# A change to a kernel

A Trainium2 kernel in raw Bass. Each change is traced through the code before it is run; then its result is given, and at the end why.

## The inputs

From the reference program:

~~~python
D_MODEL = 1024
BATCH = 1
SEQ = 512
DEPTH = 2
DEC_BATCH = 1
DEC_SEQ = 64
PAST_LEN = 512
CHUNK = 64
N_A_LAYERS = DEPTH // 2
N_B_LAYERS = DEPTH - N_A_LAYERS
M_HEADS = 8
M_DV = D_MODEL // M_HEADS
M_DK = M_DV // 2
M_IN = 2 * M_HEADS * M_DK + 2 * D_MODEL + 2 * M_HEADS
A_HEADS = 8
A_DH = D_MODEL // (2 * A_HEADS)
N_BUCKETS = 32
MAX_DISTANCE = 128
Q_BLOCK = 128
D_FF = -(-8 * D_MODEL // (3 * 256)) * 256
EPS = 1e-6
NEG_BIG = -1e30
kernel_name = 'yoco_mlstm_diffattn_stream_step'
_drawn_inputs = setup_inputs
def setup_inputs(seed: int = 0) -> dict:
    key = jax.random.key(seed)
    ks = jax.random.split(key, 40)
    def nrm(k, shape, scale):
        return jax.random.normal(k, shape, jnp.float32) * scale
    def gain(k, shape):
        return 1.0 + nrm(k, shape, 0.02)
    fan = D_MODEL ** -0.5
    b_in = nrm(ks[12], (N_A_LAYERS, M_HEADS), 0.1)
    b_f = jnp.linspace(3.0, 6.0, M_HEADS, dtype=jnp.float32)[None, :] + nrm(ks[13], (N_A_LAYERS, M_HEADS), 0.1)
    return {
        'x_prompt': nrm(ks[0], (BATCH, SEQ, D_MODEL), 1.0),
        'x_sample': nrm(ks[1], (DEC_BATCH, DEC_SEQ, D_MODEL), 1.0),
        'c_prompt': nrm(ks[2], (BATCH, D_MODEL), 1.0),
        'c_sample': nrm(ks[3], (DEC_BATCH, D_MODEL), 1.0),
        'state_mlstm_C': nrm(ks[4], (N_A_LAYERS, DEC_BATCH, M_HEADS, M_DK, M_DV), 0.1),
        'state_mlstm_n': nrm(ks[5], (N_A_LAYERS, DEC_BATCH, M_HEADS, M_DK), 0.1),
        'state_mlstm_m': jax.random.uniform(ks[6], (N_A_LAYERS, DEC_BATCH, M_HEADS), jnp.float32, 0.0, 2.0),
        'cache_k': nrm(ks[7], (DEC_BATCH, PAST_LEN, A_HEADS, 2, A_DH), 1.0),
        'cache_v': nrm(ks[8], (DEC_BATCH, PAST_LEN, A_HEADS, 2 * A_DH), 1.0),
        'ada_w': nrm(ks[9], (DEPTH, D_MODEL, 6 * D_MODEL), 0.5 * fan),
        'ada_b': nrm(ks[10], (DEPTH, 6 * D_MODEL), 0.02),
        'norm_g': gain(ks[11], (DEPTH, 2, D_MODEL)),
        'mlstm_w_in': nrm(ks[14], (N_A_LAYERS, D_MODEL, M_IN), fan),
        'mlstm_b_gates': jnp.concatenate([b_in, b_f], axis=-1),
        'mlstm_head_g': gain(ks[15], (N_A_LAYERS, M_HEADS, M_DV)),
        'mlstm_w_out': nrm(ks[16], (N_A_LAYERS, D_MODEL, D_MODEL), fan),
        'kv_norm_g': gain(ks[17], (D_MODEL,)),
        'w_k': nrm(ks[18], (D_MODEL, D_MODEL), fan),
        'w_v': nrm(ks[19], (D_MODEL, D_MODEL), fan),
        'k_norm_g': gain(ks[20], (A_DH,)),
        'attn_w_q': nrm(ks[21], (N_B_LAYERS, D_MODEL, D_MODEL), fan),
        'q_norm_g': gain(ks[22], (N_B_LAYERS, A_DH)),
        'attn_lambda': nrm(ks[23], (N_B_LAYERS, 4, A_DH), 0.1),
        'attn_head_g': gain(ks[24], (N_B_LAYERS, 2 * A_DH)),
        'attn_w_o': nrm(ks[25], (N_B_LAYERS, D_MODEL, D_MODEL), fan),
        'rel_bias': nrm(ks[26], (N_BUCKETS, A_HEADS), 0.5),
        'ffn_w_gate': nrm(ks[27], (DEPTH, D_MODEL, D_FF), fan),
        'ffn_w_up': nrm(ks[28], (DEPTH, D_MODEL, D_FF), fan),
        'ffn_w_down': nrm(ks[29], (DEPTH, D_FF, D_MODEL), D_FF ** -0.5),
    }
def setup_inputs(seed=0):
    import zlib
    import numpy as np
    out = dict(_drawn_inputs(seed))
    spreads = {}
    factors = {'mlstm_head_g': 8.0,
     'kv_norm_g': 2.85,
     'k_norm_g': 2.943,
     'q_norm_g': 8.0,
     'attn_head_g': 99.202,
     'cache_v': 35.438}
    for name, (base, spread) in spreads.items():
        noise = np.random.default_rng([zlib.crc32(name.encode()), seed]).standard_normal(out[name].shape)
        drawn = base * np.exp(spread * noise) if base else spread * noise
        out[name] = __import__('jax').numpy.asarray(drawn.astype(out[name].dtype))
    for name, factor in factors.items():
        out[name] = (out[name] * factor).astype(out[name].dtype)
    return out
~~~

## The kernel

This version passes the check below. Parts that the changes do not touch are left out, as marked.

~~~python
import math
from contextlib import ExitStack
import numpy as np
import concourse.bass as bass
from concourse import mybir
F32 = mybir.dt.float32
F32R = mybir.dt.float32r
ALU = mybir.AluOpType
ACT = mybir.ActivationFunctionType
AX = mybir.AxisListType
P = 128
D = 1024
KT = D // P
TP, TS = 512, 64
T = TP + TS
HT = T // 2
PH = TP - HT
TW = T + 2
TT = 5
H = 8
DK = 64
F = 2816
FT = F // P
FH = FT // 2
PAST = 512
EPS = 1e-6
NEG = -1e30
LINE = 704
# ... lines 29 to 31 left out
FFN_HALF = 2 * FH + KT
U_AK = U_FFN0 + 2 * FFN_HALF
U_AV, U_AQ, U_AO = U_AK + 8, U_AK + 16, U_AK + 24
# ... lines 35 to 43 left out
ADA_QUADS = 48
C_ID, C_MEAN, C_BLK, C_HEAD, C_OHC, C_CAUSAL, C_SEL2, C_ONE = 0, 128, 256, 384, 512, 576, 704, 768
NCONST = 776
# ... lines 47 to 53 stand in the diff
SPLIT3 = ((0, 0), (0, 1), (1, 0))
class Steps:
    def __init__(self, eng, sem):
        self.eng, self.sem, self.n, self.turns = eng, sem, 0, 0
# ... lines 58 to 60 left out
    def wait(self, but=0):
        self.eng.wait_ge(self.sem, self.turns + (self.n - but))
def loop(eng, count, body, steps=None, per_turn=0):
    if count == 1:
        body(0)
        return
    start = steps.n if steps else 0
    with eng.Fori(0, count) as i:
        if steps:
            steps.turns = i * per_turn
        body(i)
    if steps:
        assert steps.n - start == per_turn, (steps.n - start, per_turn)
        steps.n, steps.turns = start + per_turn * count, 0
def build(nc, x_in, cond, consts, small, oh_line, table, w_stream, w_down, ada_w, c0n_in, kcache, vcache,
          line_dram, y_out, cp_out, cs_out, m_out, k_out, vp_out, vs_out):
    with ExitStack() as ctx:
        sem = lambda name: ctx.enter_context(nc.semaphore(name))
        psum = ctx.enter_context(nc.psum_tensor("psum", [P, 8, 512], F32))
        base = -(-nc.sbuf_base // 32) * 32
        top = [base]
        def at(name, shape, offset, dt=F32):
            return nc.alloc_sbuf_tensor_at(name, shape, dt, offset=offset)
        def new(name, shape, dt=F32):
            off = top[0]
            top[0] += -(-int(np.prod(shape[1:])) * 4 // 32) * 32
            return at(name, shape, off, dt)
        half_act = KT * TW * 4
        arena = top[0]
        top[0] += 2 * FH * T * 4
        buf_at = [top[0], top[0] + 2 * half_act]
# ... lines 92 to 94 left out
        w_parts = [[new(f"w_{part}{s}", [P, FH, P], F32R) for part in ("hi", "lo")] for s in range(2)]
        raw_at = arena + 2 * FH * T * 4 + 4 * half_act + KT * T * 4
        tail_at = [raw_at + (n * FH + KT) * P * 4 for n in range(6)]
        ring_at = top[0]
        ada_ring = new("ada_ring", [P, 2, KT, P])
        cst = new("cst", [P, NCONST])
        sml = new("sml", [P, NSMALL])
        mod = new("mod", [P, 12 * KT, 2])
        gain = new("gain", [P, 4, KT, 2])
        rstd = new("rstd", [P, T])
        tmp = new("tmp", [P, 6, T])
# ... lines 106 to 118 left out
        off = buf_at[1] + half_act + LINE * 4 + 32
# ... lines 120 to 123 left out
        off = arena
# ... lines 125 to 131 left out
        c_sb = [at(f"c_sb{n}", [P, 2, 129], tail_at[n]) for n in range(3)]
        cs_sb = [at(f"cs_sb{n}", [P, 2, 129], tail_at[4 + n]) for n in range(2)]
        hid = [at(f"hid_{part}", [P, FH, T], arena + i * FH * T * 4, F32R) for i, part in enumerate(("hi", "lo"))]
        kt_sb = at("kt_sb", [P, H, T], arena)
        v_sb = at("v_sb", [P, TT, D], arena + H * T * 4)
# ... lines 137 to 152 stand in the diff
        cs_tiles = [cst[:, C_HEAD:C_HEAD + P].rearrange("p (k c) -> p k c", c=32),
                    cst[:, C_MEAN + 32:C_MEAN + P].rearrange("p (k c) -> p k c", c=32),
                    cs_last[:, :].unsqueeze(1)]
        cs_col = lambda k: cs_tiles[0][:, k, :] if k < 4 else cs_tiles[1][:, k - 4, :] if k < 7 else cs_last[:, :]
        mean_sq = cst[:, C_MEAN:C_MEAN + 1].broadcast_to([P, P])
# ... lines 158 to 171 left out
        hi_split, lo_split = sem("hi_split"), sem("lo_split")
        unit_done = sem("unit_done")
        evac = [sem(f"evac{s}") for s in range(2)]
        v_tail = sem("v_tail")
        sq_ready, acc_done, ms_ready, ms_read, y0_ready, rstd_ready = (
            sem(n) for n in ("sq_ready", "acc_done", "ms_ready", "ms_read", "y0_ready", "rstd_ready"))
        hi_ready = [sem(f"hi_ready{a}") for a in range(7)]
        lo_ready = [sem(f"lo_ready{a}") for a in range(7)]
# ... lines 180 to 193 left out
        den_read, ssq_ready, z_ready, fy_ready, f_ready, hn_act, hn_dve, turned, vn_ready = (
            sem(n) for n in ("den_read", "ssq_ready", "z_ready", "fy_ready", "f_ready", "hn_act", "hn_dve", "turned", "vn_ready"))
        ksq_ready, kms_ready, ky_ready, kz_ready, k_ready = (
# ... lines 197 to 202 stand in the diff
            sem(n) for n in ("sc_mm", "scored", "exped", "weighted", "at_mm", "at_ready", "av_done"))
        o_out, osq_ready, oms_ready, oz_ready, oy_ready, ov_ready = (
            sem(n) for n in ("o_out", "osq_ready", "oms_ready", "oz_ready", "oy_ready", "ov_ready"))
# ... lines 206 to 225 left out
        EPSC = tiny[:, 170:171]
        qgs, ahg = tiny[:, 168:169], tiny[:, 169:170]
        shift_sb = tiny[:, 172:176].rearrange("p (s g) -> p s g", g=2)
# ... lines 229 to 235 left out
        def wait_evac(eng, u0, i=0):
            if u0 // 2 > 0:
                eng.wait_ge(evac[u0 % 2], i + u0 // 2)
# ... lines 239 to 241 left out
        def _(sp):
            def load_unit(u0, i=0):
                src, blocks = (w_down, FH) if is_down(u0) else (w_stream, KT)
                if u0 >= 2:
                    sp.wait_ge(lo_split, i * 2 + (u0 - 1))
                sp.dma_start(raw[:, u0 % 2, 0:blocks * P], src[i * 2 + stream_index(u0)]).then_inc(raw_in[u0 % 2], 16)
# ... lines 248 to 294 left out
            def load_rows(h):
                if h == 0:
                    sp.wait_ge(rows_stored, 32)
                    sp.wait_ge(line_stored, 16)
                    sp.dma_start(m_out, row(R_MU, TP - 1)).then_inc(m_stored, 16)
                a, p = h % 2, h // 2
                sp.dma_start(dec[:, h, 0:T], line_dram[h, 1:2, 0:T].broadcast_to([P, T])).then_inc(rows_in[h // 4], 16)
                sp.dma_start(qw[a * DK:(a + 1) * DK, p, P:T], line_dram[h, 2:3, P:T].broadcast_to([DK, T - P])).then_inc(rows_in[h // 4], 16)
# ... lines 303 to 335 left out
            for u in range(85, 93):
                load_unit(u)
                spread_line(8 + u - 85)
            def load_head(h):
# ... lines 340 to 348 stand in the diff
                for c in range(2):
                    sp.dma_start(bias_s[c * TS:(c + 1) * TS, s],
# ... lines 351 to 362 stand in the diff
                load_pairs(U_FFN1 + hf * FFN_HALF + 2 * FH, KT // 2)
        @block.gpsimd
        def _(pool):
            steps = Steps(pool, pool_step)
            def split_unit(u0, i=0, parts=None):
                s, n = u0 % 2, (FH if is_down(u0) else KT)
                src = raw[:, s, 0:n * P]
                hi, lo = ((parts or w_parts[s])[part][:, 0:n].rearrange("p k c -> p (k c)") for part in range(2))
                pool.wait_ge(raw_in[s], i * 16 + 16 * (u0 // 2 + 1))
                if u0 >= 2 and parts is None:
                    pool.wait_ge(unit_done, i * 2 + (u0 - 1))
                separate(pool)
                pool.tensor_scalar(hi, src, 1.0, 0.0, ALU.mult, ALU.add).then_inc(hi_split, 1)
                pool.wait_ge(hi_split, i * 2 + (u0 + 1))
                pool.tensor_tensor(lo, src, hi.bitcast(F32), ALU.subtract).then_inc(lo_split, 1)
# ... lines 378 to 387 left out
            pool.memset(c0n[:, :, :, :], 0.0).then_inc(c_zero, 1)
            split_unit(0)
            split_unit(1)
# ... lines 391 to 408 stand in the diff
                    steps.wait()
                    steps(pool.tensor_scalar(t, t, -0.5, 1.5, ALU.mult, ALU.add))
# ... lines 411 to 417 stand in the diff
                split_pairs(U_FFN1 + hf * FFN_HALF, FH)
                split_pairs(U_FFN1 + hf * FFN_HALF + 2 * FH, KT // 2)
        @block.tensor
        def _(pe):
            mm = pe.matmul
            def project(u0, i, parts, nk=KT, shift=0, ready=None, bank=None, k0=0, k1=None, weights=None):
                s = u0 % 2
                weights = weights or w_parts[s]
                b = 2 * s if bank is None else bank
                if k0 == 0:
                    pe.wait_ge(lo_split, i * 2 + (u0 + 1))
                    wait_evac(pe, u0, i)
                for k in range(k0, nk if k1 is None else k1):
                    if ready:
                        pe.wait_ge(ready[0], ready[1] + k)
                    for n, (wp, ap) in enumerate(SPLIT3):
                        for half in range(2):
                            n_cols = HT + 2 * (half and shift)
                            last = mm(psum[:, b + half, 0:n_cols], weights[wp][:, k, :],
                                      parts[ap][:, k, half * HT:half * HT + n_cols],
                                      start=(k == 0 and n == 0), stop=(k == nk - 1 and n == 2))
                if k1 is None:
                    last.then_inc(unit_done, 1)
# ... lines 441 to 446 left out
            def modulate(p):
                for half in range(2):
                    pe.wait_ge(ada_in[half], 16 * (p + 1))
# ... lines 450 to 454 left out
            def project_values(u0, a, tails, ada0=None, between=None):
                parts = act[BUF[a]]
                for nh in range(2):
                    for kp in range(4):
                        u = u0 + 4 * nh + kp
                        s = u % 2
                        pe.wait_ge(lo_split, u + 1)
# ... lines 462 to 619 left out
            def ffn(u0, a, norm, hid0, quads=False):
                for hf in range(2):
                    f = u0 + hf * FFN_HALF
                    project(f, 0, act[BUF[a]], shift=1, ready=(lo_ready[a], 2) if hf == 0 else None)
                    if hf == 0:
                        if norm == N_FFN0:
                            pe.wait_ge(vn_ready, H)
                        else:
                            pe.wait_ge(oz_ready, H)
                            pe.wait_ge(oy_ready, H)
# ... lines 630 to 654 left out
            def head_sums(c0, i=0):
                pe.wait_ge(ksq_ready, i * 2 + (c0 + 1))
                if c0 > 0:
                    pe.wait_ge(ky_ready, i * 2 + c0)
                    pe.wait_ge(kz_ready, i * 2 + c0)
                else:
                    pe.wait_ge(rstd_ready, 3)
                for half in range(2):
                    last = mm(psum[:, 6 + half, 0:HT], cst[:, C_BLK:C_BLK + P], ksq[:, half * HT:(half + 1) * HT],
                              start=True, stop=True)
                last.then_inc(kms_ready, 1)
            def att_scores(g):
                h, qt = divmod(g, 5)
                if qt == 0:
                    pe.wait_ge(stream_in[h % 2], 80 * (h // 2 + 1))
# ... lines 670 to 688 stand in the diff
                last.then_inc(sc_mm, 1)
            project(U_AK, 0, act[1], ready=(lo_ready[A_KV], 1))
            pe.wait_ge(ms_read, 2)
# ... lines 692 to 700 left out
            def key_pair(i):
                project(U_AK + 2, i, act[1])
                head_sums(1, i)
                project(U_AK + 3, i, act[1])
                head_sums(2, i)
            loop(pe, 3, key_pair)
            pe.wait_ge(rcol_ready, 1)
# ... lines 708 to 729 stand in the diff
                        last = pe.transpose(psum[:, 4, kt * P:(kt + 1) * P], p[:, kt * P:(kt + 1) * P], ident)
                else:
                    for kt in range(5):
                        n = P if kt < 4 else TS
                        last = mm(psum[0:n, 4, kt * DK:(kt + 1) * DK], p[:, kt * P:kt * P + n], selr[:, h % 2, :],
                                  start=True, stop=True)
                last.then_inc(at_mm, 1)
            def att_values(g):
                h, qt = divmod(g, 5)
# ... lines 739 to 746 stand in the diff
                                  atr[:, g % 2, kt * P:(kt + 1) * P], start=(kt == 0), stop=(kt == qt))
                else:
# ... lines 749 to 794 stand in the diff
        def _(sa):
            steps = Steps(sa, act_step)
            af = sa.activation
            grp = ((0, 0, TP), (1, TP, T))
# ... lines 799 to 806 left out
            def norm_guess(n):
                sa.wait_ge(ms_read, n + 1 + (n > N_KV))
                af(rstd[:, :], tmp[:, 2, :], ACT.Abs_reciprocal_sqrt).then_inc(y0_ready, 1)
            def shift_hi(a, c):
                af(act[BUF[a]][0][:, :, T:TW], mod[:, c * KT:(c + 1) * KT, :], ACT.Copy).then_inc(hi_ready[a], 1)
            def scaled_hi(a, scale, m0, i=0):
# ... lines 813 to 815 left out
                last.then_inc(hi_ready[a], 1)
# ... lines 817 to 821 left out
            for tile, k0, k1 in ((cs_tiles[0], 0, 4), (cs_tiles[1], 4, 7), (cs_tiles[2], 7, 8)):
                af(tile[:, :, 0:2], cs_in[:, k0:k1, :], ACT.Silu).then_inc(silu_ready, 1)
# ... lines 824 to 829 left out
            for m in range(KT):
# ... lines 831 to 836 left out
                af(act[0][0][:, m, 0:T], xr[:, m, :], ACT.Copy).then_inc(hi_ready[A_IN], 1)
            sa.wait_ge(unit_done, 1)
            af(as2(row(R_IG)), psum[0:H, 0:2, 0:HT], ACT.Identity, bias=sml[0:H, S_BG:S_BG + 1])
            af(as2(row(R_F)), psum[32:32 + H, 0:2, 0:HT], ACT.Identity,
               bias=sml[32:32 + H, S_BG:S_BG + 1]).then_inc(evac[0], 1)
# ... lines 842 to 939 left out
            def hidden(c0, u0):
                def tile(i, first=False):
# ... lines 942 to 949 left out
                    af(hid[0][:, i, :], tmp[:, 5, :], ACT.Copy).then_inc(hhi_ready, 1)
# ... lines 951 to 957 left out
            sa.wait_ge(unit_done, U_FFN0 + FFN_HALF)
# ... lines 959 to 962 left out
            def kq_square(c, u):
                s = u % 2
                kq = kf[:, c % 2, :]
                sa.wait_ge(evac[s], u // 2 + 1)
                if c >= H:
                    for g, c0, c1 in grp:
                        steps(af(kq[:, c0:c1], kq[:, c0:c1], ACT.Identity, bias=shift_sb[:, c % 2, g:g + 1]))
                    steps.wait()
                if c >= 1:
                    sa.wait_ge(kms_ready, c)
                af(ksq[:, :], kq, ACT.Square).then_inc(ksq_ready, 1)
            def kq_guess(c):
                sa.wait_ge(kz_ready, c + 1)
                af(tmp[:, 3, :], tmp[:, 2, :], ACT.Abs_reciprocal_sqrt).then_inc(ky_ready, 1)
# ... lines 977 to 983 left out
            def att_values_out(nh):
                sa.wait_ge(unit_done, U_AV + 4 * nh + 4)
                for tt in (0, 1, 4):
                    r = slice(0, P) if tt < 4 else slice(TS, P)
                    n = P if tt < 4 else TS
                    last = af(v_sb[0:n, tt, 512 * nh:512 * nh + 512], psum[r, tt, :], ACT.Copy, scale=rcol[r, tt:tt + 1])
                    if tt == 1:
                        last.then_inc(evac[0], 2)
                last.then_inc(v_tail, 1)
            sa.wait_ge(rcol_ready, 1)
# ... lines 994 to 1012 stand in the diff
                sa.wait_ge(scored, g + 1)
                if qt < 4:
                    for c in range(2):
                        q = p[:, c * 512:c * 512 + (qt + 1) * P]
# ... lines 1017 to 1020 left out
            def att_by_key(g):
                qt = g % 5
                sa.wait_ge(at_mm, g + 1)
                if g >= 2:
                    sa.wait_ge(av_done, g - 1)
                n = (qt + 1) * P if qt < 4 else 4 * DK
                last = af(atr[:, g % 2, 0:n], psum[:, 4, 0:n], ACT.Copy)
# ... lines 1028 to 1071 stand in the diff
            feed(U_AO, N_FFN1, [(A_FFN1, gain_of(3))])
            norm_guess(N_FFN1)
            sa.wait_ge(kv_stored, 48)
            hidden(2 * FH, U_FFN1)
            sa.wait_ge(unit_done, U_FFN1 + FFN_HALF)
            hidden(3 * FH, U_FFN1 + FFN_HALF)
            d = U_FFN1 + FFN_HALF + 2 * FH
            for m in range(KT):
                sa.wait_ge(evac[(d + m) % 2], (d + m) // 2 + 1)
# ... lines 1081 to 1085 left out
        def _(ve):
# ... lines 1087 to 1089 left out
            tt_, ts_, stt = ve.tensor_tensor, ve.tensor_scalar, ve.scalar_tensor_tensor
# ... lines 1091 to 1094 left out
            def modulation(n0, n1, done, norm=None):
# ... lines 1096 to 1099 left out
                steps.wait()
                last = tt_(mod[:, n0:n1, :], by_unit(cols)[:, :, 0:2],
                           sml[:, S_ADAB + 2 * n0:S_ADAB + 2 * n1].rearrange("p (m g) -> p m g", g=2), ALU.add)
                if norm:
                    steps(last)
                    steps.wait()
# ... lines 1106 to 1108 left out
            def modulation_four(q, i=0):
# ... lines 1110 to 1113 left out
                tt_(mod[:, bass.ds(i * 4 + n0, 4), :], by_unit(quad_cols)[:, :, 0:2],
                    sml[:, bass.ds(i * 8 + (S_ADAB + 2 * n0), 8)].rearrange("p (m g) -> p m g", g=2), ALU.add).then_inc(quad_mod, 1)
# ... lines 1116 to 1347 left out
            def core_state(p):
                ve.wait_ge(state_mm, p + 1)
                halves2 = [(a, slice(a * DK, (a + 1) * DK)) for a in range(2)]
                add = lambda j: psum[:, 3, TS + 129 * j:TS + 129 * j + 129] if j < 3 else psum[:, 4, P:P + 129]
# ... lines 1352 to 1390 left out
            ve.wait_ge(lo_ready[A_HN], H)
# ... lines 1392 to 1410 left out
            def kq_raw(c, u):
                s = u % 2
                ve.wait_ge(unit_done, u + 1)
                if c >= 2:
                    ve.wait_ge(k_ready, c - 1)
                if c >= H:
                    ve.tensor_copy(shift_sb[:, c % 2, :], psum[:, 2 * s + 1, HT:HT + 2])
                tt_(as2(kf[:, c % 2, :]), halves(2 * s), as2(rstd[:, :]), ALU.mult).then_inc(evac[s], 1)
            def kq_mean(c):
                ve.wait_ge(kms_ready, c + 1)
                if c >= 1:
                    ve.wait_ge(k_ready, c)
                ts_(as2(tmp[:, 2, :]), halves(6), EPS, None, ALU.add).then_inc(kz_ready, 1)
            def kq_finish(c):
                ve.wait_ge(kz_ready, c + 1)
# ... lines 1426 to 1436 stand in the diff
                    ve.wait_ge(mask_ready, h + 1)
                if g >= 3:
                    ve.wait_ge(at_mm, g - 2)
                if qt < 4:
                    nk = (qt + 1) * P
                    for c in range(2):
                        steps(ve.tensor_tensor_reduce(p[:, c * 512:c * 512 + nk], psum[:, b + c, 0:nk],
                                                      bias_p[h % 2][:, 512 - nk:512], 1.0, -3e38, ALU.add, ALU.max,
                                                      mx[:, g % 3, c:c + 1]))
                    n = 2
                else:
                    steps(ve.tensor_tensor_reduce(as2(p[:, 0:T]), halves(b), as2(bias_s[:, h % 2, :]), 1.0, -3e38,
                                                  ALU.add, ALU.max, mx[:, g % 3, 0:1]))
                    n = 1
                steps.wait()
                ts_(nmx[:, g % 3, 0:n], mx[:, g % 3, 0:n], -1.0, None, ALU.mult).then_inc(scored, 1)
# ... lines 1453 to 1455 left out
            ts_(zcol, psum[:, 4, 0:TT], EPS, None, ALU.add).then_inc(ms_read, 1)
# ... lines 1457 to 1464 left out
            for nh in range(2):
                ve.wait_ge(unit_done, U_AV + 4 * nh + 4)
                for tt in (2, 3):
                    last = ts_(v_sb[:, tt, 512 * nh:512 * nh + 512], psum[:, tt, :], rcol[:, tt:tt + 1], None, ALU.mult)
# ... lines 1469 to 1484 stand in the diff
                ve.wait_ge(exped, g + 1)
                n = 2 if qt < 4 else 1
                steps(ve.reciprocal(r[:, 0:n], den[:, g % 3, 0:n]))
                steps.wait()
                if qt < 4:
                    nk = (qt + 1) * P
                    steps(ts_(p[:, 512:512 + nk], p[:, 512:512 + nk], r[:, 1:2], LAMC, ALU.mult, ALU.mult))
                    steps.wait()
                    stt(out=p[:, 0:nk], in0=p[:, 0:nk], scalar=r[:, 0:1], in1=p[:, 512:512 + nk],
                        op0=ALU.mult, op1=ALU.add).then_inc(weighted, 1)
                else:
# ... lines 1496 to 1519 stand in the diff
            acc_clear(4)
            residual(U_AO, LAYER + GATE_A, N_FFN1, [(A_FFN1, gain_of(3))])
            norm_rstd(N_FFN1)
# ... lines 1523 to 1552 left out
def _small(i):
# ... lines 1554 to 1557 left out
    s[:, S_KG] = np.tile(i["k_norm_g"], 2)
# ... lines 1559 to 1617 left out
~~~

## The check

Each version is built for the chip and then run in the instruction-level simulator with its race detector on. The run must end, and the outputs must be finite and agree with the reference within bounds. A version can fail by a data race, a semaphore race, a deadlock, NaN or inf, wrong values, a read of memory that it has not written, or a refusal by the build. The simulator fills memory that was never written with NaN and refuses most reads of bytes that still belong to an earlier tile. The race detector takes semaphore waits and drains, with what follows from them, as order. Queue order serves between TensorE's matmuls and transposes, except in the row-tile case below; on another engine it does not order a compute instruction's write after an earlier compute instruction's read, whatever the distance. It also counts as data races, when nothing orders them, two engines on one PSUM bank and 32-partition quadrant, reads included; two matmuls from different row tiles of one tiling mode into one bank and quadrant; and two Pool instructions in which different Q7 cores both read or both write the same 16 partitions, the cores being counted from each operand's start partition. A wait on an engine's compute instruction covers its earlier compute instructions. Most reads of SBUF or PSUM bytes last written under another tensor's name are refused, padding included.

## Change 1, to the kernel above

~~~diff
--- before.py
+++ after.py
@@ -47,7 +47,7 @@
 S_NG, S_KVG, S_MHG, S_KG, S_QG, S_AHG, S_BG, S_M0, S_LAM, S_ADAB = 0, 64, 80, 88, 89, 90, 91, 92, 93, 349
 NSMALL = S_ADAB + 192
 A_IN, A_HN, A_FFN0, A_KV, A_Q, A_O, A_FFN1 = range(7)
-BUF = [0, 1, 0, 1, 0, 1, 0]
+BUF = [0, 1, 0, 1, 0, 0, 1]
 SHIFT = [0, 0, 1, 0, 1, 0, 1]
 N_IN, N_FFN0, N_KV, N_FFN1 = range(4)
 GATE_A, SH_B, GATE_B, LAYER = 2, 3, 5, 6
@@ -137,16 +137,18 @@
         qn_off = arena + (H * T + TT * D) * 4
         kf = at("kf", [P, 2, T], qn_off)
         ksq = at("ksq", [P, T], qn_off + 8 * T)
-        q_sb = at("q_sb", [P, H, TW], buf_at[1])
-        o0 = buf_at[0]
+        o1 = buf_at[1]
         assert qn_off - arena + 12 * T + 8 * T <= 2 * FH * T * 4
         bias_s = at("bias_s", [P, 2, T], qn_off + 12 * T)
-        bias_p = [at(f"bias_p{s}", [P, 512], off) for s, off in enumerate((ring_at, o0))]
-        kc_sb = [at(f"kc_sb{s}", [P, PAST], off + 2048) for s, off in enumerate((ring_at, o0))]
-        vc_sb = [at(f"vc_sb{s}", [P, 4, P], off + 4096) for s, off in enumerate((ring_at, o0))]
-        sc = at("sc", [P, 3, 1024], o0 + 16896)
-        atr = at("atr", [P, 2, 512], o0 + 29184)
-        selr = at("selr", [P, 2, DK], o0 + 33280)
+        bias_p = [at(f"bias_p{s}", [P, 512], off) for s, off in enumerate((ring_at, o1))]
+        kc_sb = [at(f"kc_sb{s}", [P, PAST], off + 2048) for s, off in enumerate((ring_at, o1))]
+        vc_sb = [at(f"vc_sb{s}", [P, 4, P], off + 4096) for s, off in enumerate((ring_at, o1))]
+        sc = at("sc", [P, 3, 1024], o1 + 6144)
+        atr = at("atr", [P, 2, 512], o1 + 18432)
+        selr = at("selr", [P, 2, DK], o1 + 22528)
+        q_sb = at("q_sb", [P, 2, T], o1 + 23040)
+        zq, yq, tq = (at(f"q_norm{n}", [P, T], o1 + 23040 + (8 + 4 * n) * T) for n in range(3))
+        assert 23040 + 20 * T <= 2 * half_act
         ident = cst[:, C_ID:C_ID + P]
         one_col = cst[:, C_ONE:C_ONE + 1]
         cs_in = tmp[:, 5, 0:2 * KT].rearrange("p (k g) -> p k g", g=2)
@@ -197,6 +199,7 @@
             sem(n) for n in ("ksq_ready", "kms_ready", "ky_ready", "kz_ready", "k_ready"))
         rcol_ready, kv_stored, mask_ready = sem("rcol_ready"), sem("kv_stored"), sem("mask_ready")
         lam_dot, lam_exp, xr_ready = sem("lam_dot"), sem("lam_exp"), sem("xr_ready")
+        q_half_mm, q_half_read = sem("q_half_mm"), sem("q_half_read")
         diag_ready, wexp_ready, pv_done = sem("diag_ready"), sem("wexp_ready"), sem("pv_done")
         stream_in = [sem(f"stream_in{s}") for s in range(2)]
         sc_mm, scored, exped, weighted, at_mm, at_ready, av_done = (
@@ -340,9 +343,10 @@
                 s = h % 2
                 if h == 0:
                     sp.wait_ge(ada_mv, 16)
+                    sp.wait_ge(unit_done, U_AK)
                     sp.wait_ge(line_spread, 16 * H)
                 elif h == 1:
-                    sp.wait_ge(unit_done, U_AO)
+                    sp.wait_ge(unit_done, U_AQ)
                 else:
                     sp.wait_ge(av_done, 5 * (h - 1))
                 sp.dma_start(bias_p[s][:, :], bass.AP(line_dram.tensor, h * P * LINE + 191, [[LINE - 1, P], [1, 512]])).then_inc(stream_in[s], 16)
@@ -351,12 +355,15 @@
                                  bass.AP(line_dram.tensor, h * P * LINE + 63, [[LINE - 1, TS], [1, T]])).then_inc(stream_in[s], 16)
                 sp.dma_start(kc_sb[s][:, :], kcache[h]).then_inc(stream_in[s], 16)
                 sp.dma_start(vc_sb[s][:, :, :].rearrange("p k e -> p (k e)"), vcache[h]).then_inc(stream_in[s], 16)
-            for u in range(U_AK, U_AO + 4):
+            for u in range(U_AK, U_AQ + 3):
                 load_unit(u)
-                if u == U_AO:
+                if u == U_AK + 2:
                     load_head(0)
             for h in range(1, H):
+                load_unit(U_AQ + 2 + h)
                 load_head(h)
+            load_unit(U_AO + 2)
+            load_unit(U_AO + 3)
             load_pairs(U_AO + 4, 2)
             for hf in range(2):
                 load_pairs(U_FFN1 + hf * FFN_HALF, FH)
@@ -391,18 +398,19 @@
             split_unit(2, parts=w_q1)
             split_pairs(3, 26)
             pool.wait_ge(state_stored, 128)
-            for u0, pairs in ((55, 4), (63, 11), (85, 4), (93, 13)):
+            for u0, pairs in ((55, 4), (63, 11), (85, 4), (93, 9)):
                 split_pairs(u0, pairs)
             for h in range(-1, H):
                 if h + 1 < H:
+                    split_unit(U_AQ + 3 + h)
                     pool.wait_ge(stream_in[(h + 1) % 2], 80 * ((h + 1) // 2 + 1))
                     pool.memset(bias_p[(h + 1) % 2][0:64, 448:512], NEG).then_inc(mask_ready, 1)
                 if h >= 1:
-                    z, y, t, v, o = (tmp[:, n, :] for n in (1, 2, 3, 4, 5))
+                    z, y, t, o = (tmp[:, n, :] for n in (1, 2, 3, 5))
                     pool.wait_ge(oy_ready, h)
                     pool.wait_ge(oz_ready, h)
-                    if h >= 2:
-                        pool.wait_ge(lo_ready[A_O], h - 1)
+                    if h == 1:
+                        pool.wait_ge(kv_stored, 48)
                     steps(pool.tensor_tensor(t, y, y, ALU.mult))
                     steps.wait()
                     steps(pool.tensor_tensor(t, t, z, ALU.mult))
@@ -411,7 +419,7 @@
                     steps.wait()
                     steps(pool.tensor_tensor(t, t, y, ALU.mult))
                     steps.wait()
-                    pool.tensor_tensor(v, t, o, ALU.mult).then_inc(ov_ready, 1)
+                    pool.tensor_tensor(kt_sb[:, h - 1, :], t, o, ALU.mult).then_inc(ov_ready, 1)
                     pool.wait_ge(ov_ready, h)
             split_pairs(119, 3)
             for hf in range(2):
@@ -670,19 +678,18 @@
                     pe.wait_ge(k_ready, H + h + 1)
                 if g >= 2:
                     pe.wait_ge(scored, g - 1)
-                elif g == 0:
-                    wait_evac(pe, U_AO)
-                    wait_evac(pe, U_AO + 1)
-                b = 2 * (g % 2)
+                else:
+                    wait_evac(pe, U_AQ + 2 + g)
+                b = 2 * ((g + 1) % 2)
                 if qt < 4:
                     nk = (qt + 1) * P
                     for c in range(2):
                         r = slice(DK * c, DK * c + DK)
-                        last = mm(psum[:, b + c, 0:nk], q_sb[r, h, qt * P:(qt + 1) * P], kt_sb[r, h, 0:nk], start=True, stop=True)
+                        last = mm(psum[:, b + c, 0:nk], q_sb[r, h % 2, qt * P:(qt + 1) * P], kt_sb[r, h, 0:nk], start=True, stop=True)
                 else:
                     for c in range(2):
                         r = slice(DK * c, DK * c + DK)
-                        q = q_sb[r, h, TP:T]
+                        q = q_sb[r, h % 2, TP:T]
                         mm(psum[r, b, 0:HT], q, kc_sb[h % 2][r, 0:HT], start=True, stop=True)
                         mm(psum[r, b + 1, 0:PAST - HT], q, kc_sb[h % 2][r, HT:PAST], start=True, stop=True)
                         last = mm(psum[r, b + 1, PAST - HT:HT], q, kt_sb[r, h, TP:T], start=True, stop=True)
@@ -708,22 +715,50 @@
             project_values(U_AV, A_KV, 2)
             head_sums(7)
             project(U_AQ, 0, act[0], shift=1, ready=(lo_ready[A_Q], 2))
-            project(U_AQ + 1, 0, act[0], shift=1)
+            project(U_AQ + 1, 0, act[0], shift=1, k1=4)
             head_sums(8)
-            def query_pair(i):
-                project(U_AQ + 2, i, act[0], shift=1)
-                head_sums(9, i)
-                project(U_AQ + 3, i, act[0], shift=1)
-                head_sums(10, i)
-            loop(pe, 3, query_pair)
-            att_scores(0)
-            att_scores(1)
-            head_sums(15)
+            project(U_AQ + 1, 0, act[0], shift=1, k0=4)
+            def query_part(n, i0, i1):
+                u = U_AQ + n
+                if i0 == 0:
+                    pe.wait_ge(lo_split, u + 1)
+                    if n == 2:
+                        pe.wait_ge(kz_ready, H + 1)
+                    else:
+                        wait_evac(pe, u + 1)
+                elif i0 == 24:
+                    pe.wait_ge(q_half_read, n - 1)
+                for i in range(i0, i1):
+                    half, j = divmod(i, 3 * KT)
+                    wp, ap = SPLIT3[j % 3]
+                    n_cols = HT + 2 * half
+                    last = mm(psum[:, 7, 0:n_cols], w_parts[u % 2][wp][:, j // 3, :],
+                              act[0][ap][:, j // 3, half * HT:half * HT + n_cols], start=(j == 0), stop=(j == 3 * KT - 1))
+                if i1 == 24:
+                    last.then_inc(q_half_mm, 1)
+                elif i1 == 48:
+                    last.then_inc(unit_done, 1)
+            def query_sums(n):
+                pe.wait_ge(ksq_ready, H + n + 1)
+                pe.wait_ge(kz_ready, H + n)
+                if n >= 3:
+                    pe.wait_ge(oz_ready, n - 2)
+                mm(psum[:, 6, :], cst[:, C_BLK:C_BLK + P], ksq[:, 0:TP], start=True, stop=True)
+            def query_sums_sample(n):
+                if n >= 2:
+                    pe.wait_ge(at_ready, 5 * n - 6)
+                mm(psum[:, 4, 384:448], cst[:, C_BLK:C_BLK + P], ksq[:, TP:T], start=True, stop=True).then_inc(kms_ready, 1)
             def att_turn(g):
                 h, qt = divmod(g, 5)
                 pe.wait_ge(weighted, g + 1)
                 if g >= 1:
                     pe.wait_ge(at_ready, g)
+                if qt == 0 and h + 1 < H:
+                    pe.wait_ge(kz_ready, H + h + 2)
+                elif qt == 1 and h >= 1:
+                    pe.wait_ge(o_out, h)
+                elif qt == 2 and h >= 1:
+                    pe.wait_ge(oz_ready, h)
                 p = sc[:, g % 3]
                 if qt < 4:
                     for kt in range(qt + 1):
@@ -739,8 +774,8 @@
                 pe.wait_ge(at_ready, g + 1)
                 if h >= 1:
                     pe.wait_ge(o_out, h)
-                    if qt == 4:
-                        pe.wait_ge(oz_ready, h)
+                if qt == 4 and h + 2 < H:
+                    pe.wait_ge(kz_ready, H + h + 3)
                 if qt < 4:
                     for kt in range(qt + 1):
                         last = mm(psum[:, 5, qt * P:(qt + 1) * P], v_sb[:, kt, h * P:(h + 1) * P],
@@ -749,46 +784,67 @@
                     for kt in range(5):
                         n = P if kt < 4 else TS
                         w = vc_sb[h % 2][:, kt, :] if kt < 4 else v_sb[0:TS, 4, h * P:(h + 1) * P]
-                        last = mm(psum[:, 7, 0:TS], w, atr[0:n, g % 2, kt * DK:(kt + 1) * DK], start=(kt == 0), stop=(kt == 4))
+                        last = mm(psum[:, 4, 448:512], w, atr[0:n, g % 2, kt * DK:(kt + 1) * DK], start=(kt == 0), stop=(kt == 4))
                 last.then_inc(av_done, 1)
             def att_sums(h):
                 pe.wait_ge(osq_ready, h + 1)
+                pe.wait_ge(kz_ready, min(2 * H, H + h + 3))
                 if h >= 1:
                     pe.wait_ge(oz_ready, h)
-                    pe.wait_ge(oy_ready, h)
                 mm(psum[:, 6, :], mean_sq, tmp[:, 0, 0:TP], start=True, stop=True)
-                mm(psum[:, 7, 64:128], mean_sq, tmp[:, 0, TP:T], start=True, stop=True).then_inc(oms_ready, 1)
+            def att_sums_sample(h):
+                pe.wait_ge(o_out, h + 1)
+                pe.wait_ge(at_ready, min(5 * H, 5 * h + 6))
+                mm(psum[:, 4, 448:512], mean_sq, tmp[:, 0, TP:T], start=True, stop=True).then_inc(oms_ready, 1)
+            def out_step(k):
+                pe.wait_ge(lo_ready[A_O], k + 1)
+                for j in range(2):
+                    s = (U_AO + j) % 2
+                    for n, (wp, ap) in enumerate(SPLIT3):
+                        for half in range(2):
+                            last = mm(psum[:, 2 * s + half, 0:HT], w_parts[s][wp][:, k, :],
+                                      act[BUF[A_O]][ap][:, k, half * HT:(half + 1) * HT],
+                                      start=(k == 0 and n == 0), stop=(k == KT - 1 and n == 2))
+                    if k == KT - 1:
+                        last.then_inc(unit_done, 1)
             pe.wait_ge(v_tail, 4)
             for g in range(5 * H + 3):
-                if 2 <= g < 5 * H:
+                p, s = divmod(g, 5)
+                if g == 0:
+                    query_part(2, 0, 8)
+                if g < 5 * H:
                     att_scores(g)
+                if p + 2 < H and g > 0:
+                    query_part(p + 2, *((0, 8), (8, 16), (16, 24), (24, 36), (36, 48))[s])
+                if s == 1 and p + 1 < H:
+                    query_sums(p + 1)
+                elif s == 2 and p >= 1:
+                    att_values(g - 3)
+                elif s == 3 and p >= 1:
+                    att_sums(p - 1)
+                if s == 1 and p + 1 < H:
+                    query_sums_sample(p + 1)
+                elif s == 3 and p >= 1:
+                    att_sums_sample(p - 1)
                 if 0 <= g - 2 < 5 * H:
                     att_turn(g - 2)
-                if g >= 3:
+                if g >= 3 and (s != 2 or p == 0):
                     att_values(g - 3)
-                if g >= 8 and (g - 8) % 5 == 0 and g < 5 * H + 3:
-                    att_sums((g - 8) // 5)
-            pe.wait_ge(scored, 5 * H)
-            for j in range(2):
-                pe.wait_ge(lo_split, U_AO + j + 1)
-                wait_evac(pe, U_AO + j)
-            for k0, k1 in ((0, KT - 1), (KT - 1, KT)):
-                for j in range(2):
-                    s = (U_AO + j) % 2
-                    for k in range(k0, k1):
-                        pe.wait_ge(lo_ready[A_O], k + 1)
-                        if j == 0 and k == 2:
-                            att_sums(H - 1)
-                        for n, (wp, ap) in enumerate(SPLIT3):
-                            for half in range(2):
-                                last = mm(psum[:, 2 * s + half, 0:HT], w_parts[s][wp][:, k, :],
-                                          act[1][ap][:, k, half * HT:(half + 1) * HT],
-                                          start=(k == 0 and n == 0), stop=(k == KT - 1 and n == 2))
-                    if k1 == KT:
-                        last.then_inc(unit_done, 1)
+                if g >= 5 * H:
+                    if s == 0:
+                        pe.wait_ge(scored, 5 * H)
+                        for j in range(2):
+                            pe.wait_ge(lo_split, U_AO + j + 1)
+                            wait_evac(pe, U_AO + j)
+                    out_step(s)
+            for k in range(3, KT):
+                if k == 5:
+                    att_sums(H - 1)
+                    att_sums_sample(H - 1)
+                out_step(k)
             def o_pair(i):
-                project(U_AO + 2, i, act[1])
-                project(U_AO + 3, i, act[1])
+                project(U_AO + 2, i, act[BUF[A_O]])
+                project(U_AO + 3, i, act[BUF[A_O]])
             loop(pe, 3, o_pair)
             ffn(U_FFN1, A_FFN1, N_FFN1, 2 * FH)
         @block.scalar
@@ -994,19 +1050,25 @@
             att_values_out(0)
             att_values_out(1)
             kq_guess(H - 1)
-            for c in range(H, 2 * H):
-                if c > H:
-                    kq_guess(c - 1)
-                kq_square(c, U_AQ + c - H)
-                if c == H + 1:
-                    sa.wait_ge(k_ready, H)
-                    sa.wait_ge(evac[1], U_AQ // 2)
-                    sa.wait_ge(v_tail, 4)
-                    sa.dma_start(k_out, kt_sb[:, :, :]).then_inc(kv_stored, 16)
-                    sa.wait_ge(evac[0], U_AQ // 2 + 1)
-                    sa.dma_start(vp_out, v_sb[:, 0:4, :]).then_inc(kv_stored, 16)
-                    sa.dma_start(vs_out, v_sb[0:TS, 4, :]).then_inc(kv_stored, 16)
-            kq_guess(2 * H - 1)
+            kq_square(H, U_AQ)
+            sa.wait_ge(k_ready, H)
+            sa.wait_ge(evac[1], U_AQ // 2)
+            sa.wait_ge(v_tail, 4)
+            sa.dma_start(k_out, kt_sb[:, :, :]).then_inc(kv_stored, 16)
+            sa.wait_ge(evac[0], U_AQ // 2 + 1)
+            sa.dma_start(vp_out, v_sb[:, 0:4, :]).then_inc(kv_stored, 16)
+            sa.dma_start(vs_out, v_sb[0:TS, 4, :]).then_inc(kv_stored, 16)
+            kq_guess(H)
+            def query_z(n):
+                sa.wait_ge(kms_ready, H + n + 1)
+                sa.wait_ge(k_ready, H + n)
+                af(zq[:, TP:T], psum[:, 4, 384:448], ACT.Identity, bias=EPSC)
+                af(zq[:, 0:TP], psum[:, 6, :], ACT.Identity, bias=EPSC).then_inc(kz_ready, 1)
+            def query_guess(n):
+                sa.wait_ge(kz_ready, H + n + 1)
+                steps(af(yq[:, :], zq[:, :], ACT.Ln))
+                steps.wait()
+                af(yq[:, :], yq[:, :], ACT.Exp, scale=-0.5).then_inc(ky_ready, 1)
             def att_exp(g):
                 h, qt = divmod(g, 5)
                 p = sc[:, g % 3]
@@ -1028,44 +1090,68 @@
                 if qt == 4:
                     last = af(atr[0:TS, g % 2, n:n + DK], psum[0:TS, 4, n:n + DK], ACT.Copy)
                 last.then_inc(at_ready, 1)
-            def head_out(h):
+            def out_sample(h):
                 sa.wait_ge(av_done, 5 * h + 5)
                 if h >= 1:
                     sa.wait_ge(ov_ready, h)
-                af(tmp[:, 5, 0:TP], psum[:, 5, :], ACT.Copy)
-                af(tmp[:, 5, TP:T], psum[:, 7, 0:TS], ACT.Copy).then_inc(o_out, 1)
+                af(tmp[:, 5, TP:T], psum[:, 4, 448:512], ACT.Copy)
+            def out_prompt(h):
+                af(tmp[:, 5, 0:TP], psum[:, 5, :], ACT.Copy).then_inc(o_out, 1)
                 sa.wait_ge(o_out, h + 1)
                 if h >= 1:
                     sa.wait_ge(oms_ready, h)
                 af(tmp[:, 0, :], tmp[:, 5, :], ACT.Square).then_inc(osq_ready, 1)
-            def head_guess(h):
+            def z_sample(h):
                 sa.wait_ge(oms_ready, h + 1)
                 if h >= 1:
                     sa.wait_ge(ov_ready, h)
-                af(tmp[:, 1, 0:TP], psum[:, 6, :], ACT.Identity, bias=EPSC, scale=D / P)
-                af(tmp[:, 1, TP:T], psum[:, 7, 64:128], ACT.Identity, bias=EPSC, scale=D / P).then_inc(oz_ready, 1)
+                af(tmp[:, 1, TP:T], psum[:, 4, 448:512], ACT.Identity, bias=EPSC, scale=D / P)
+            def z_prompt(h):
+                af(tmp[:, 1, 0:TP], psum[:, 6, :], ACT.Identity, bias=EPSC, scale=D / P).then_inc(oz_ready, 1)
+            def head_guess(h):
                 sa.wait_ge(oz_ready, h + 1)
                 steps(af(tmp[:, 2, :], tmp[:, 1, :], ACT.Ln))
                 steps.wait()
                 af(tmp[:, 2, :], tmp[:, 2, :], ACT.Exp, scale=-0.5).then_inc(oy_ready, 1)
             def head_hi(h):
+                if h == 0:
+                    sa.wait_ge(unit_done, U_AO)
                 sa.wait_ge(ov_ready, h + 1)
-                af(act[1][0][:, h, 0:T], tmp[:, 4, :], ACT.Copy, scale=ahg).then_inc(hi_ready[A_O], 1)
+                af(act[BUF[A_O]][0][:, h, 0:T], kt_sb[:, h, :], ACT.Copy, scale=ahg).then_inc(hi_ready[A_O], 1)
             sa.preload_act_table_set("natural_log_exp_and_others")
             for g in range(5 * H):
+                p, s = divmod(g, 5)
+                queries, out = p + 1 < H, p >= 1
                 if g >= 2:
                     att_by_key(g - 2)
+                if s == 1 and queries:
+                    query_z(p + 1)
+                elif s == 2 and out:
+                    out_sample(p - 1)
+                elif s == 3 and out:
+                    z_sample(p - 1)
                 att_exp(g)
-                if g >= 7 and (g - 7) % 5 == 0:
-                    head_out((g - 7) // 5)
-                if g >= 9 and (g - 9) % 5 == 0:
-                    head_guess((g - 9) // 5)
-                if g >= 12 and (g - 12) % 5 == 0:
-                    head_hi((g - 12) // 5)
+                if s == 0 and queries:
+                    kq_square(H + p + 1, U_AQ + p + 1)
+                elif s == 1 and queries:
+                    query_guess(p + 1)
+                elif s == 2 and out:
+                    out_prompt(p - 1)
+                elif s == 3 and out:
+                    z_prompt(p - 1)
+                elif s == 4 and out:
+                    head_guess(p - 1)
+                if p == H - 2:
+                    head_hi(s)
+                elif p == H - 1 and s == 3:
+                    head_hi(5)
             att_by_key(5 * H - 2)
             att_by_key(5 * H - 1)
+            out_sample(H - 1)
+            out_prompt(H - 1)
             head_hi(H - 2)
-            head_out(H - 1)
+            z_sample(H - 1)
+            z_prompt(H - 1)
             head_guess(H - 1)
             head_hi(H - 1)
             shift_hi(A_FFN1, LAYER + SH_B)
@@ -1426,11 +1512,11 @@
                 ve.wait_ge(ky_ready, c + 1)
                 steps(newton(tmp[:, 3, :], tmp[:, 2, :], tmp[:, 4, :], tmp[:, 5, :]))
                 steps.wait()
-                dst, g = (kt_sb[:, c, :], sml[:, S_KG:S_KG + 1]) if c < H else (q_sb[:, c - H, 0:T], qgs)
+                dst, g = (kt_sb[:, c, :], sml[:, S_KG:S_KG + 1]) if c < H else (q_sb[:, (c - H) % 2, :], qgs)
                 stt(out=dst, in0=kf[:, c % 2, :], scalar=g, in1=tmp[:, 5, :], op0=ALU.mult, op1=ALU.mult).then_inc(k_ready, 1)
             def att_score(g):
                 h, qt = divmod(g, 5)
-                b, p = 2 * (g % 2), sc[:, g % 3]
+                b, p = 2 * ((g + 1) % 2), sc[:, g % 3]
                 ve.wait_ge(sc_mm, g + 1)
                 if qt == 0:
                     ve.wait_ge(stream_in[h % 2], 80 * (h // 2 + 1))
@@ -1469,16 +1555,30 @@
                 last.then_inc(evac[1], 2)
             kq_mean(H - 1)
             kq_finish(H - 1)
-            for c in range(H, 2 * H):
-                if c > H:
-                    kq_mean(c - 1)
-                kq_raw(c, U_AQ + c - H)
-                if c > H:
-                    kq_finish(c - 1)
-            att_score(0)
-            att_score(1)
-            kq_mean(2 * H - 1)
-            kq_finish(2 * H - 1)
+            kq_raw(H, U_AQ)
+            kq_mean(H)
+            kq_finish(H)
+            kq_raw(H + 1, U_AQ + 1)
+            def query_first(n):
+                ve.wait_ge(q_half_mm, n - 1)
+                tt_(kf[:, n % 2, 0:HT], psum[:, 7, 0:HT], rstd[:, 0:HT], ALU.mult).then_inc(q_half_read, 1)
+            def query_second(n):
+                u = U_AQ + n
+                ve.wait_ge(unit_done, u + 1)
+                ve.tensor_copy(shift_sb[:, n % 2, :], psum[:, 7, HT:HT + 2])
+                tt_(kf[:, n % 2, HT:T], psum[:, 7, 0:HT], rstd[:, HT:T], ALU.mult).then_inc(evac[u % 2], 1)
+            def query_newton(n):
+                ve.wait_ge(kz_ready, H + n + 1)
+                ve.wait_ge(ky_ready, H + n + 1)
+                steps(tt_(tq[:, :], yq[:, :], yq[:, :], ALU.mult))
+                steps.wait()
+                steps(stt(out=tq[:, :], in0=tq[:, :], scalar=-0.5, in1=zq[:, :], op0=ALU.mult, op1=ALU.mult))
+            def query_finish(n):
+                steps.wait()
+                steps(stt(out=yq[:, :], in0=tq[:, :], scalar=1.5, in1=yq[:, :], op0=ALU.add, op1=ALU.mult))
+                steps.wait()
+                stt(out=q_sb[:, n % 2, :], in0=kf[:, n % 2, :], scalar=qgs, in1=yq[:, :],
+                    op0=ALU.mult, op1=ALU.mult).then_inc(k_ready, 1)
             def att_weight(g):
                 h, qt = divmod(g, 5)
                 p, r = sc[:, g % 3], rec[:, g % 3]
@@ -1496,24 +1596,34 @@
                     ts_(selr[:, h % 2, :], cst[:, C_SEL2:C_SEL2 + DK], r[:, 0:1], VEC, ALU.mult, ALU.mult).then_inc(weighted, 1)
             def head_lo(h):
                 ve.wait_ge(hi_ready[A_O], h + 1)
-                stt(out=act[1][1][:, h, 0:T], in0=tmp[:, 4, :], scalar=ahg, in1=act[1][0][:, h, 0:T].bitcast(F32),
+                stt(out=act[BUF[A_O]][1][:, h, 0:T], in0=kt_sb[:, h, :], scalar=ahg, in1=act[BUF[A_O]][0][:, h, 0:T].bitcast(F32),
                     op0=ALU.mult, op1=ALU.subtract).then_inc(lo_ready[A_O], 1)
             for g in range(5 * H + 1):
-                if 2 <= g < 5 * H:
+                p, s = divmod(g, 5)
+                if g < 5 * H:
                     att_score(g)
                 if g >= 1:
                     att_weight(g - 1)
-                if 13 <= g < 5 * H and (g - 13) % 5 == 0:
-                    head_lo((g - 13) // 5)
+                if s == 2 and p + 2 < H:
+                    query_first(p + 2)
+                elif s == 4 and p + 2 < H:
+                    query_second(p + 2)
+                if s == 2 and p + 1 < H:
+                    query_newton(p + 1)
+                elif s == 3 and p + 1 < H:
+                    query_finish(p + 1)
+                if p == H - 2:
+                    head_lo(s)
+                elif p == H - 1 and s == 3:
+                    head_lo(5)
             head_lo(H - 2)
-            z, y, t, v, o = (tmp[:, n, :] for n in (1, 2, 3, 4, 5))
+            z, y, t, o = (tmp[:, n, :] for n in (1, 2, 3, 5))
             ve.wait_ge(oy_ready, H)
             ve.wait_ge(oz_ready, H)
             ve.wait_ge(ov_ready, H - 1)
-            ve.wait_ge(lo_ready[A_O], H - 1)
             steps(newton(y, z, t, t))
             steps.wait()
-            tt_(v, t, o, ALU.mult).then_inc(ov_ready, 1)
+            tt_(kt_sb[:, H - 1, :], t, o, ALU.mult).then_inc(ov_ready, 1)
             ve.wait_ge(ov_ready, H)
             head_lo(H - 1)
             shift_lo(A_FFN1, LAYER + SH_B)
~~~

### Trace

1. Hunks in order.
- `BUF`: A_O moves to buffer 0, A_FFN1 to buffer 1.
- Layout: `bias_p[1]`, `kc_sb[1]`, `vc_sb[1]`, `sc`, `atr`, `selr`, a two-slot `q_sb` and new `zq`, `yq`, `tq` go to `buf_at[1]`.
- New semaphores `q_half_mm`, `q_half_read`.
- SP: `load_head(0)` earlier, with `unit_done >= U_AK`; `load_head(1)` waits `U_AQ`; query units loaded inside the head loop.
- Pool: 9 pairs instead of 13, `split_unit(U_AQ + 3 + h)` in the head loop; the normed output goes to `kt_sb[:, h - 1]`.
- PE: score banks `2 * ((g + 1) % 2)`; `query_part` in bank 7; `query_sums` bank 6; sample sums and sample values in bank 4, columns 384:448 and 448:512; `out_step`.
- ACT: `query_z`, `query_guess`, split output and z reads.
- DVE: `query_first`, `query_second`, `query_newton`, `query_finish`.

2. Constants and space. `FFN_HALF` = 22 + 8 = 30. Pool splits (85, 4) then 93, so U_AK = 93, U_AV = 101, U_AQ = 109, U_AO = 117. 93 + 18 = 111; h = -1..6 splits 111..118; `split_pairs(119, 3)` follows. SP loads 93..111, then 112..118, then 119, 120. The counts agree. `half_act` = 8·578·4 = 18496. From `o1`: `sc` 6144..18432, `atr` to 22528, `selr` to 23040, `q_sb` to 27648, `tq` ends at 34560, under 36992.

3. Does buffer 1 get overwritten while PE reads `act[1]`? `unit_done >= 109` means unit 108, the last value unit, finished. `sc` writes follow `sc_mm`, later in PE order. `kq_finish(H)` follows `kq_raw(H)`, which waits `unit_done >= 110`. The later refill by `feed(U_AO, ...)` has its waits left out. `head_hi(0)` waits `unit_done >= 117`, raised at PE g = 29; ACT uses it at g = 30, so `act[0]` is free.

4. Deadlock in the load chain? `load_unit(113)` needs `lo_split >= 112`; Pool's split of 111 needs only `unit_done >= 110`. Split of 113 needs `unit_done >= 112` (PE g = 4), behind the mask of head 1. `load_head(2)` needs `av_done >= 5` (PE g = 7), which sits before any use of unit 114. `query_part(4, 0, 8)` at g = 10 needs split 113 only. No cycle. ACT g = 1: `query_z(1)` needs `kms_ready >= 10` from PE g = 1, which needs `kq_square(9)` from ACT g = 0 and DVE's prologue. ACT g = 30 `head_hi(0)` feeds DVE `head_lo(0)` at g = 30, which PE needs only at g = 40. `head_hi(6)` needs Pool's `ov_ready >= 7`, from `head_guess(6)` at g = 39. The chain runs forward.

5. `evac` counts. `kq_raw` for unit u waits at `u // 2 + 1`, so evac[1] is 55 after unit 109 and evac[0] is 56 after 110. `att_scores(0)`: `wait_evac(111)` gives evac[1] >= 55, banks 2, 3, those of unit 109. `att_scores(1)`: evac[0] >= 56, banks 0, 1. `query_part(n, 0)` for n = 3: `wait_evac(113)` gives evac[1] >= 56, which is `query_second(2)`. For n = 4: evac[0] >= 57, `query_second(3)`. For n = 2, `kz_ready >= 9` is `kq_mean(8)`, the last read of banks 6, 7. The second half waits `q_half_read >= n - 1`. Bank 7 is ordered.

6. Bank 6. `query_sums(n)` waits `kz_ready >= H + n` and `oz_ready >= n - 2`, the `z_prompt` of head n - 3 at ACT g = 5(n - 2) + 3. `att_sums(h)` waits `kz_ready >= H + h + 3`, which is `query_z(h + 2)`. For h = 6, 7 the cap 16 is `query_z(7)`. Each reader precedes the next writer.

7. Bank 4, PE writes against ACT reads.
- g = 5p + 1: `query_sums_sample(n)` waits `at_ready >= 5n - 6` = `att_by_key(5p - 2)`. `att_turn(5p - 1)` writes columns 0:320 next. ACT reads `att_by_key(5p - 1)`, then `query_z`. For p = 0 no turn is present. `att_values(5p - 2)` uses bank 5.
- g = 5p + 2: `att_values(5p - 1)` waits `at_ready >= 5p` and `kz_ready >= H + h + 3` = `query_z(p + 1)`. For p = 7 no query exists. `att_turn(5p)` waits `kz_ready >= H + p + 2`, the same event.
- ACT then runs `att_by_key(5p)` and `out_sample`. PE g = 5p + 3: `att_sums_sample` waits `o_out >= h + 1` and `at_ready >= 5p + 1`; `att_turn(5p + 1)` overwrites 0:256. ACT reads `att_by_key(5p + 1)`, then `z_sample`, then `z_prompt` raises `oz_ready`.
- `att_turn(5p + 2)` waits `oz_ready >= p`. `att_turn(5p + 3)` writes all 512 columns after `at_ready`.
- Does `z_sample` collide with the turn of the same trip? It follows `att_by_key(5p + 1)`, which waits `at_mm`. `out_sample` likewise follows `att_by_key(5p)`.
- Tail: `att_values(39)` at g = 42 waits `at_ready >= 40`; `att_sums_sample(7)` waits `o_out >= 8`.
The Trainium skill, "PSUM — Partial Sum Buffer", states that a first matmul clears the bank's bits, not its data; the five-matmul group at 448:512 is contiguous on PE, so no group is broken.

8. `kf` slots. `query_first(n)` writes `kf[:, n % 2, 0:HT]` at DVE g = 5(n - 2) + 2. Its last DVE reader is `query_finish(n - 2)` at g = 5(n - 3) + 3 (for n = 2, `kq_finish(8)`), whose `k_ready` increment DVE does not wait on. It is covered otherwise: `att_score(5(n - 2))` waits `sc_mm`, and PE's `att_scores` waited `k_ready >= H + h + 1` for h = n - 2. ACT's Square of that slot precedes `kms_ready`, then `kz_ready`, which DVE waited on.

9. `q_sb` slots. `query_finish(n)` at g = 5(n - 1) + 3 overwrites the slot of head n - 2, whose last scores were covered by `sc_mm` waits. `kq_finish(8)` writes slot 0 under the same name before head 0.

10. `zq`, `yq`, `tq`. `query_z(n)` waits `k_ready >= H + n`, covering DVE's reads of `zq` and `yq` for n - 1, and ACT's earlier Ln through `ky_ready`. `tq` is rewritten after `steps.wait()` calls. The update y·(1.5 − 0.5·z·y²) is the Newton step. `shift_sb` slot n % 2 was read by `kq_square(H + n - 2)`, covered by `kz_ready`.

11. `tmp` overlap between `kq_finish(8)` (2..5) and ACT's `out_sample(0)` at g = 7: ordered through `av_done`, behind `k_ready >= 9`. `kq_mean(8)` precedes `kq_finish(8)` with its own waits.

12. `kt_sb[:, h - 1]` overwrite by Pool. PE's last read is `att_scores(5(h - 1) + 4)`, before `oms_ready`, hence before `oz_ready >= h`. The `k_out` store is covered by `kv_stored >= 48` at h = 1. For DVE's write of `kt_sb[:, 7]`, `ov_ready >= 7` carries the same wait. The dropped `lo_ready[A_O]` waits guarded `tmp[:, 4]`, which no longer carries the output. `tmp[:, 3]` passes from Pool to DVE under `ov_ready >= H - 1`.

13. `out_step`. `scored >= 40` frees banks 0..3; `wait_evac(117)`, `wait_evac(118)` (evac[1] >= 58, evac[0] >= 59) are `query_second(6)`, `query_second(7)`. Interleaved turns use banks 4, 5 only. `att_sums(7)` at k = 5 precedes the need for `lo_ready >= 8`. `unit_done` rises for 117, then 118. `project(U_AQ + 1, k1=4)` and `k0=4` keep one group in banks 0, 1, with `head_sums(8)` in 6, 7.

14. `load_head(0)` into `ada_ring` now waits `ada_mv >= 16` and `unit_done >= 93`; the last ring readers are in lines left out.

15. No printed line shows an unordered access, a cycle or a miscount. The riskiest new access is the sharing of bank 4, closed by `pe.wait_ge(kz_ready, H + h + 3)` and `pe.wait_ge(oz_ready, h)`. The forecast is a pass.

Verdict before the run: it passes the check (chance of passing: 66 in 100).

### Result

The version passed the check. It also gave the right result on a Trainium2 chip.

## Why change 1 passed

A near version failed with a data race:

~~~text
PsumBankConflict: PSUM bank conflict (core 0): Activation READ(psum) and the earlier PE WRITE(psum) both use PSUM bank 4, partitions 0-31, and nothing orders them: the earlier instruction is PE instruction #6849 and engine Activation is only synchronized with PE instructions through #6848.
Prior Instruction I-6146 :  PE Matmult wait:S[at_ready]>=3 out=[dt.float32@psum_set+2432:[[4096, 128], [1, 64]]] in=[dt.float32@ksq_94_set+512:[[576, 128], [1, 64]], dt.float32@cst_56_set+256:[[776, 128], [1, 128]]] start_tensor_calc=True stop_tensor_calc=True tile_size=(128, 128) tile_position=(0, 0)  update:S[kms_ready]++1
[cut]
~~~

From that version to this one:

~~~diff
--- before.py
+++ after.py
@@ -747,5 +747,5 @@
             def query_sums_sample(n):
                 if n >= 2:
-                    pe.wait_ge(at_ready, 5 * n - 7)
+                    pe.wait_ge(at_ready, 5 * n - 6)
                 mm(psum[:, 4, 384:448], cst[:, C_BLK:C_BLK + P], ksq[:, TP:T], start=True, stop=True).then_inc(kms_ready, 1)
             def att_turn(g):
@@ -823,10 +823,10 @@
                 elif s == 3 and p >= 1:
                     att_sums(p - 1)
-                if 0 <= g - 2 < 5 * H:
-                    att_turn(g - 2)
                 if s == 1 and p + 1 < H:
                     query_sums_sample(p + 1)
                 elif s == 3 and p >= 1:
                     att_sums_sample(p - 1)
+                if 0 <= g - 2 < 5 * H:
+                    att_turn(g - 2)
                 if g >= 3 and (s != 2 or p == 0):
                     att_values(g - 3)
~~~

The tightest place is PSUM bank 4, shared by `att_turn`, `att_values`, `query_sums_sample` and `att_sums_sample` on PE and read by ACT. The rule comes from the check and from the Trainium skill, "PSUM — Partial Sum Buffer": two engines on one bank and quadrant collide even on disjoint columns, and matmuls complete in program order.

The message names `query_sums_sample(2)` at g = 6: offset 2432 = 4·512 + 384, wait `at_ready >= 3` = 5·2 − 7, update `kms_ready`. In the near version it was issued after `att_turn(4)`. The reader is likely `att_by_key(4)`: its `sa.wait_ge(at_mm, g + 1)` covered PE through #6848, while the write was #6849.

The passing version issues both sample matmuls before `att_turn(g - 2)`, so the `at_mm` wait covers them too. The near version had the same gap behind `att_sums_sample`; the printed message does not name it.

Once moved ahead, the matmul no longer inherits the turn's `pe.wait_ge(at_ready, g)`, which is 4 for `att_turn(4)`. So `5 * n - 6` gives 4 for n = 2 and holds the write behind `att_by_key(3)`. The move without the raised count: not run.

The trace in hindsight. Step 7 decided it: it put `query_sums_sample` before the turn and matched `5n - 6` to `att_by_key(5p - 2)`. It never stated that the `at_mm` wait of `att_by_key(5p - 1)` covers the sample write through PE order, the edge the near version lacked; step 15 named the `kz_ready` and `oz_ready` waits instead.

Step 5 is false in "`kq_raw` for unit u waits at `u // 2 + 1`": `kq_raw` waits `unit_done >= u + 1` and increments `evac[s]`; `kq_square` holds that wait. The values 55 and 56 stand.

Steps 3 and 14 rested on left-out lines; the pass shows no race was reported there.

To carry over. When a small matmul is placed in spare columns of a PSUM bank that another engine reads, check that it is, or is issued before, the PE instruction whose increment the next reader waits on, and that it waits for the previous reader of that bank. After moving it ahead of a neighbour, recount the waits it used to inherit from that neighbour.
